# Move of the later-tile modulation pieces from the vector to the scalar engine, with new placement and timing of the projection weight buffers and an earlier third norm

A Trainium2 kernel in raw Bass, reviewed for correctness before it was run.

## The reference

~~~python
import functools
import jax
import jax.numpy as jnp
from jax import lax
import numpy as np
D_MODEL = 1024
BATCH = 1
SEQ = 1024
DEPTH = 1
DEC_BATCH = 8
DEC_SEQ = 4
PAST_LEN = 8192
PAGE_SIZE = 128
D_MIX = D_MODEL
D_ATTN = D_MIX // 2
D_CONV = D_MIX - D_ATTN
HEAD_DIM = 64
N_HEADS = D_ATTN // HEAD_DIM
N_KV_HEADS = 2
GROUP = N_HEADS // N_KV_HEADS
KV_DIM = N_KV_HEADS * HEAD_DIM
WINDOW = 128
ATTN_BLOCK = WINDOW
WIN_BUF = min(WINDOW, PAST_LEN)
CONV_W = 3
IN_SPLITS = (D_ATTN, D_ATTN + KV_DIM, D_ATTN + 2 * KV_DIM,
             D_ATTN + 2 * KV_DIM + D_CONV, D_ATTN + 2 * KV_DIM + 2 * D_CONV)
IN_COLS = D_ATTN + 2 * KV_DIM + 3 * D_CONV
N_ADA = 6
PEER_HEADS = 8
N_KEYS = 128
N_EXPERTS = N_KEYS * N_KEYS
PEER_TOPK = 16
D_KEY = 256
D_HALF = D_KEY // 2
PEER_BLOCK = 256
EPS = 1e-6
NEG_INF = -1e30
kernel_name = 'hymba_conv_swa_peer_step'
def rmsnorm(x, g):
    xf = x.astype(jnp.float32)
    y = xf * lax.rsqrt(jnp.mean(xf * xf, axis=-1, keepdims=True) + EPS)
    return (y * g.astype(jnp.float32)).astype(x.dtype)
def alibi_slopes():
    h = jnp.arange(1, N_HEADS + 1, dtype=jnp.float32)
    return jnp.exp2(-8.0 * h / N_HEADS).reshape(N_KV_HEADS, GROUP)
def attn_core(q, k, v, dist, valid, sinks):
    s = jnp.einsum('nbqkgd,nbskd->nbkgqs', q, k, preferred_element_type=jnp.float32) * (HEAD_DIM ** -0.5)
    s = s - alibi_slopes()[:, :, None, None] * dist[:, None, None]
    s = jnp.where(valid[:, None, None], s, NEG_INF)
    sink = sinks.astype(jnp.float32).reshape(N_KV_HEADS, GROUP)[:, :, None, None]
    m = jnp.maximum(jnp.max(s, axis=-1, keepdims=True), sink)
    p = jnp.exp(s - m)
    w = p / (jnp.sum(p, axis=-1, keepdims=True) + jnp.exp(sink - m))
    o = jnp.einsum('nbkgqs,nbskd->nbqkgd', w, v.astype(jnp.float32))
    return o.astype(q.dtype)
def window_attention_prompt(q, k, v, sinks):
    b, s = q.shape[:2]
    nb = s // ATTN_BLOCK
    qb = q.reshape(b, nb, ATTN_BLOCK, N_KV_HEADS, GROUP, HEAD_DIM)
    def band(t):
        tb = t.reshape(b, nb, ATTN_BLOCK, N_KV_HEADS, HEAD_DIM)
        prev = jnp.pad(tb, ((0, 0), (1, 0), (0, 0), (0, 0), (0, 0)))[:, :-1]
        return jnp.concatenate([prev, tb], axis=2)
    blk = jnp.arange(nb)[:, None, None]
    qpos = blk * ATTN_BLOCK + jnp.arange(ATTN_BLOCK)[None, :, None]
    kpos = (blk - 1) * ATTN_BLOCK + jnp.arange(2 * ATTN_BLOCK)[None, None, :]
    d = qpos - kpos
    valid = (d >= 0) & (d < WINDOW) & (kpos >= 0)
    o = attn_core(qb, band(k), band(v), d.astype(jnp.float32), valid, sinks)
    return o.reshape(b, s, D_ATTN)
def prompt_attend(q, k, v, sinks):
    return window_attention_prompt(q, k, v, sinks), k[:, -WIN_BUF:], v[:, -WIN_BUF:]
def sample_attend(q, k, v, k_buf, v_buf, sinks):
    n, t = q.shape[:2]
    k_all = jnp.concatenate([k_buf.astype(k.dtype), k], axis=1)
    v_all = jnp.concatenate([v_buf.astype(v.dtype), v], axis=1)
    qpos = PAST_LEN + jnp.arange(t)
    kpos = jnp.concatenate([PAST_LEN - WIN_BUF + jnp.arange(WIN_BUF), qpos])
    d = qpos[:, None] - kpos[None, :]
    valid = (d >= 0) & (d < WINDOW) & (kpos[None, :] >= 0)
    o = attn_core(q.reshape(n, 1, t, N_KV_HEADS, GROUP, HEAD_DIM), k_all[:, None], v_all[:, None],
                  d[None].astype(jnp.float32), valid[None], sinks)
    return o.reshape(n, t, D_ATTN), k_all[:, -WIN_BUF:], v_all[:, -WIN_BUF:]
def short_conv(u, prev, w):
    t = u.shape[1]
    up = jnp.concatenate([prev.astype(u.dtype), u], axis=1)
    y = w[0] * up[:, 0:t]
    for j in range(1, CONV_W):
        y = y + w[j] * up[:, j:j + t]
    return y, up[:, -(CONV_W - 1):]
def peer_ffn(h, wq, keys, u_tab, v_tab):
    shape = h.shape
    xt = h.reshape(-1, shape[-1])
    n_tok = xt.shape[0]
    pad = (-n_tok) % PEER_BLOCK
    xb = jnp.pad(xt, ((0, pad), (0, 0))).reshape(-1, PEER_BLOCK, shape[-1])
    n_cand = PEER_TOPK * PEER_TOPK
    def block(xblk):
        q = (xblk @ wq).reshape(PEER_BLOCK, PEER_HEADS, 2, D_HALF)
        sc = jnp.einsum('thpc,hpnc->thpn', q, keys, preferred_element_type=jnp.float32)
        s_top, i_top = lax.top_k(sc, PEER_TOPK)
        cand = (s_top[:, :, 0, :, None] + s_top[:, :, 1, None, :]).reshape(PEER_BLOCK, PEER_HEADS, n_cand)
        cand_idx = (i_top[:, :, 0, :, None] * N_KEYS + i_top[:, :, 1, None, :]).reshape(PEER_BLOCK, PEER_HEADS, n_cand)
        best, pos = lax.top_k(cand, PEER_TOPK)
        experts = jnp.take_along_axis(cand_idx, pos, axis=-1)
        gates = jax.nn.softmax(best, axis=-1)
        act = jax.nn.gelu(jnp.einsum('thkd,td->thk', u_tab[experts], xblk,
                                     preferred_element_type=jnp.float32), approximate=False)
        return jnp.einsum('thk,thkd->td', (gates * act).astype(v_tab.dtype), v_tab[experts])
    y = lax.map(block, xb).reshape(-1, shape[-1])[:n_tok]
    return y.reshape(shape).astype(h.dtype)
def decoder_layer(x, c, conv_prev, attend, norm_mix_g, norm_ffn_g, w_ada, b_ada, w_in, conv_w, w_out,
                  peer_wq, peer_keys, peer_u, peer_v):
    n, t = x.shape[:2]
    mod = jax.nn.silu(c) @ w_ada + b_ada
    sh1, sc1, g1, sh2, sc2, g2 = [m[:, None, :] for m in jnp.split(mod, N_ADA, axis=-1)]
    h = rmsnorm(x, norm_mix_g) * (1 + sc1) + sh1
    q, k, v, bg, cg, hc = jnp.split(h @ w_in, IN_SPLITS, axis=-1)
    z_attn, k_state, v_state = attend(q.reshape(n, t, N_HEADS, HEAD_DIM),
                                      k.reshape(n, t, N_KV_HEADS, HEAD_DIM),
                                      v.reshape(n, t, N_KV_HEADS, HEAD_DIM))
    z_conv, conv_state = short_conv(cg * hc, conv_prev, conv_w)
    z_conv = bg * z_conv
    x = x + g1 * (jnp.concatenate([z_attn, z_conv], axis=-1) @ w_out)
    h2 = rmsnorm(x, norm_ffn_g) * (1 + sc2) + sh2
    x = x + g2 * peer_ffn(h2, peer_wq, peer_keys, peer_u, peer_v)
    return x, k_state, v_state, conv_state
def setup_inputs(seed: int = 0) -> dict:
    key = jax.random.key(seed)
    ks = jax.random.split(key, 20)
    def nrm(k, shape, scale):
        return jax.random.normal(k, shape, jnp.float32) * scale
    return {
        'x_prompt': nrm(ks[0], (BATCH, SEQ, D_MODEL), 1.0),
        'x_sample': nrm(ks[1], (DEC_BATCH, DEC_SEQ, D_MODEL), 1.0),
        'c_prompt': nrm(ks[2], (BATCH, D_MODEL), 1.0),
        'c_sample': nrm(ks[3], (DEC_BATCH, D_MODEL), 1.0),
        'cache_k': nrm(ks[4], (DEPTH, DEC_BATCH, WIN_BUF, N_KV_HEADS, HEAD_DIM), 1.0),
        'cache_v': nrm(ks[5], (DEPTH, DEC_BATCH, WIN_BUF, N_KV_HEADS, HEAD_DIM), 1.0),
        'state_conv': nrm(ks[6], (DEPTH, DEC_BATCH, CONV_W - 1, D_CONV), 1.0),
        'norm_mix_g': 1.0 + nrm(ks[7], (DEPTH, D_MODEL), 0.05),
        'norm_ffn_g': 1.0 + nrm(ks[8], (DEPTH, D_MODEL), 0.05),
        'w_ada': nrm(ks[9], (DEPTH, D_MODEL, N_ADA * D_MODEL), 0.5 * D_MODEL ** -0.5),
        'b_ada': nrm(ks[10], (DEPTH, N_ADA * D_MODEL), 0.01),
        'w_in': nrm(ks[11], (DEPTH, D_MODEL, IN_COLS), D_MODEL ** -0.5),
        'conv_w': nrm(ks[12], (DEPTH, CONV_W, D_CONV), CONV_W ** -0.5),
        'attn_sinks': nrm(ks[13], (DEPTH, N_HEADS), 1.0),
        'w_out': nrm(ks[14], (DEPTH, D_MIX, D_MODEL), D_MIX ** -0.5),
        'peer_wq': nrm(ks[15], (DEPTH, D_MODEL, PEER_HEADS * D_KEY), D_MODEL ** -0.5),
        'peer_keys': nrm(ks[16], (DEPTH, PEER_HEADS, 2, N_KEYS, D_HALF), D_HALF ** -0.5),
        'peer_u': nrm(ks[17], (DEPTH, N_EXPERTS, D_MODEL), D_MODEL ** -0.5),
        'peer_v': nrm(ks[18], (DEPTH, N_EXPERTS, D_MODEL), 1.0),
        'norm_final_g': 1.0 + nrm(ks[19], (D_MODEL,), 0.05),
    }
def reference(x_prompt, x_sample, c_prompt, c_sample, cache_k, cache_v, state_conv,
              norm_mix_g, norm_ffn_g, w_ada, b_ada, w_in, conv_w, attn_sinks, w_out,
              peer_wq, peer_keys, peer_u, peer_v, norm_final_g):
    yp, ys = x_prompt, x_sample
    kp_l, vp_l, cp_l, ks_l, vs_l, cs_l = [], [], [], [], [], []
    for l in range(DEPTH):
        weights = (norm_mix_g[l], norm_ffn_g[l], w_ada[l], b_ada[l], w_in[l], conv_w[l], w_out[l],
                   peer_wq[l], peer_keys[l], peer_u[l], peer_v[l])
        att_p = functools.partial(prompt_attend, sinks=attn_sinks[l])
        att_s = functools.partial(sample_attend, k_buf=cache_k[l], v_buf=cache_v[l], sinks=attn_sinks[l])
        conv0 = jnp.zeros((yp.shape[0], CONV_W - 1, D_CONV), yp.dtype)
        yp, kp, vp, cp = decoder_layer(yp, c_prompt, conv0, att_p, *weights)
        ys, kss, vss, css = decoder_layer(ys, c_sample, state_conv[l], att_s, *weights)
        kp_l.append(kp); vp_l.append(vp); cp_l.append(cp)
        ks_l.append(kss); vs_l.append(vss); cs_l.append(css)
    yp = rmsnorm(yp, norm_final_g)
    ys = rmsnorm(ys, norm_final_g)
    return (yp, ys, jnp.stack(kp_l), jnp.stack(vp_l), jnp.stack(cp_l),
            jnp.stack(ks_l), jnp.stack(vs_l), jnp.stack(cs_l))
_drawn_inputs = setup_inputs
def setup_inputs(seed=0):
    import zlib
    import numpy as np
    out = dict(_drawn_inputs(seed))
    spreads = {}
    factors = {'attn_sinks': 4.31}
    for name, (base, spread) in spreads.items():
        noise = np.random.default_rng([zlib.crc32(name.encode()), seed]).standard_normal(out[name].shape)
        drawn = base * np.exp(spread * noise) if base else spread * noise
        out[name] = jnp.asarray(drawn.astype(out[name].dtype))
    for name, factor in factors.items():
        out[name] = (out[name] * factor).astype(out[name].dtype)
    return out
~~~

## The kernel before

This version passed the check below.

Parts that the change does not touch are left out, as marked.

~~~python
from contextlib import ExitStack
import numpy as np
import concourse.bass as bass
from concourse import mybir
D = 1024
KT = D // 128
SEQ, NS, TS = 1024, 8, 4
NSAMP = NS * TS
T = SEQ + NSAMP
PT = SEQ // 128
TT = PT + 1
AHEAD = 3
DH, NH, NKV = 64, 8, 2
GRP = NH // NKV
WIN = 128
DC = 512
CT = DC // 128
INC = 512 + 256 + 3 * DC
NADA = 6
PH, NK, TOPK = 8, 128, 16
CAND = TOPK * TOPK
GT = 32
GROUPS = T // GT
HU = PH // 2
UNITS = 2 * GROUPS
EPS = 1e-6
NEG = -1e30
LOW = -3.0e38
RING = 8
UB = 2
NU = TOPK // UB
UBUFS = RING // UB
VB = 4
NV = TOPK // VB
VBUFS = RING // VB
# ... lines 36 to 38 left out
ALU = mybir.AluOpType
ACT = mybir.ActivationFunctionType
AX = mybir.AxisListType
def rows_of(t):
    return 128 if t < PT else NSAMP
ORDER = [0, 1, 2, 3, 4, 5] + [base + c for c in range(CT) for base in (6, 10, 14)]
LATER = PT - AHEAD
FIRST = 8 * AHEAD
CA = AHEAD * 128
NA = CA + NSAMP
NB = LATER * 128
HALF = ((0, 384), (384, NB))
EARLY = list(range(AHEAD)) + [PT]
NORMED = EARLY + list(range(AHEAD, PT))
BATCH = (slice(0, len(EARLY)), slice(len(EARLY), TT))
BESIDE = [("VN", 0), ("KN", 0), ("CK", 0), ("S", 0), ("S", 1), ("SA", 0), ("SB", 0), ("P", 0), ("P", 1), ("V", 0), ("S", 2), ("SC", 0),
          ("S", 3), ("SD", 0), ("P", 2), ("SA", 1), ("SB", 1), ("P", 3), ("V", 1), ("S", 4), ("SC", 1), ("S", 5), ("SD", 1), ("P", 4),
          ("P", 5), ("V", 2)]
AFTER = [("UT", 0), ("K", 0), ("K", 1), ("K", 2)]
def woven():
# ... lines 59 to 64 left out
    for t in range(AHEAD, TT):
        parts += [("H0", t), ("H1", t)]
        if t > AHEAD:
            parts.append(("T", t - 1))
    return parts + [("T", TT - 1)]
WOVEN = woven()
PIECES = BESIDE + AFTER + WOVEN
AT = {piece: i for i, piece in enumerate(PIECES)}
EV = [sum(kind != "H0" for kind, _ in PIECES[:i]) for i in range(len(PIECES) + 1)]
BESIDE_AT = {(6 + q // 2, q % 2): [i for i in range(len(BESIDE)) if i * 24 // len(BESIDE) == q] for q in range(24)}
WB = len(BESIDE) + len(AFTER)
LOAD = {"T": 2, "X": 2, "Q": 7, "W": 2, "VN": 1, "KN": 1, "UT": 1, "S": 2, "P": 2, "V": 2, "H0": 7, "H1": 7}
FIT, MOST = 9, (1, 3, 2, 1)
# ... lines 78 to 92 left out
GAPS = gaps()
def gap(n, q):
    return GAPS[n][q] if 0 <= n < len(GAPS) else []
def build(nc, a, out):
    ctx = ExitStack()
    with ctx:
        def sb(name, shape, dt=f32):
            return ctx.enter_context(nc.sbuf_tensor(name, shape, dt))
        def sem(name):
            return ctx.enter_context(nc.semaphore(name))
        mod_d = nc.dram_tensor("mod_d", (1 + NS, NADA * D), f32, kind="Internal").ap()
        x1_d = nc.dram_tensor("x1_d", (T, D), f32, kind="Internal").ap()
        h2T_d = nc.dram_tensor("h2T_d", (PT, 128, D), f32, kind="Internal").ap()
        sc_d = nc.dram_tensor("sc_d", (FIRST, 128, 2 * NK), f32, kind="Internal").ap()
# ... lines 107 to 135 left out
        zq = [R(16640 + D * t, KT, 128) for t in range(PT)] + [R(24832, KT, NSAMP)]
        kT = R(25088, T)
        vnat = R(26144, TT, 128)
        biasP = R(45216, NH, 256)
        S = [R(47264 + 1024 * i, GRP, 256) for i in range(2)]
        PTb = [R(49312 + 1024 * i, 2, 512) for i in range(2)]
        woutA = R(8192, KT, D)
        keysN = [R(0, PH, 128), R(36000, PH, 128)]
        x1A, h2A = [R(27296 + D * i, D) for i in range(AHEAD)], [R(30368 + D * (i % 2), D) for i in range(AHEAD)]
        vecA = [R(32416 + D * i, D) for i in range(3)]
        keysT, keysE = R(16640, 2 * PH, 128), R(44192, PH, 128)
        wqA = [R(45216 + 2048 * i, KT, 256) for i in range(3)]
        qA0, qA12 = R(40096, 2 * PH, 128), R(19712, 2 * PH, 256)
        h2T2 = R(18688, KT, 128)
        stage = [R(38048 + 256 * m, 2, NK) for m in range(6)]
        stages = R(38048, 6, 256)
        stage2 = [R(40096 + 1024 * i, 4, 256) for i in range(2)]
        hTB = R(30368, KT, NB)
        winB = [R(45216 + 1024 * i, KT, 128) for i in range(3)]
        cgB = [R(48288 + NB * i, NB) for i in range(2)]
        acc, vTB = R(49568, NB), R(50208, NB)
        utP = R(50848, DC, p=2)
        uB = R(27296, CT, NB + 2)
        wout = R(27296, KT, D)
        vecB = [R(45216 + D * i, D) for i in range(3)]
        vecS = [R(18688 + D * i, D, p=NSAMP) for i in range(3)]
        x1B, h2B, h2Tst = [R(49312, D), R(25088, D)], R(48288, D), [R(50336, KT, 128), R(26112, KT, 128)]
        wq = R(18688, KT, PH * 256)
        scb = [R(35488 + 256 * i, 2, NK) for i in range(2)]
        dsel = [R(36000 + 512 * i, TOPK, GT) for i in range(2)]
        h2r = R(37024, KT, 128)
        Yp, x2b, g2v, gfv = (R(38048 + D * i, D) for i in range(4))
        cand, cand2 = R(42144, TOPK, TOPK), R(42400, CAND)
        oh, oh2 = R(42656, TOPK, TOPK), R(42912, TOPK, TOPK)
        sc2 = R(42656, 2, NK)
        h2T = [R(43168 + D * i, KT, 128) for i in range(2)]
        qT4 = [R(45216 + 2048 * i, 2 * PH, 128) for i in range(2)]
        g2s = R(49312, D, p=NSAMP)
        fjunk = [R(43168, D), R(44192, D), R(50336, D)]
# ... lines 175 to 183 left out
        cT = sb("cT", [128, KT, 9])
        modT = sb("modT", [128, 2, KT, 9])
        ss, rinv = sb("ss", [128, 3, 2]), sb("rinv", [128, 2])
        ss9, rin9 = sb("ss9", [128, TT]), sb("rin9", [128, 4, TT])
# ... lines 188 to 208 left out
        PS = ctx.enter_context(nc.psum_tensor("PS", [128, 8, 512], f32))
        names = """const_ld table_ld row_ld state_ld cache_ld bias_ld biasS_ld mod_st pe_modT hT_sc cexp_done ct_ps ct_done
            pe_mod mod_ev ss9_done h_done pe_hT hT_ev pe_p2 p2_evA p2_evD conv_step conv_done z_convA z_conv
            piece_pe piece_ev m_done e_done p_done sm_done se_done sp_done ticked q16_done utail_done carried convB_done woutB_ld biasB_ld late_st
            wout_ld vecA_ld x1A_ld vecB_ld vecS_ld keys_ld pe_o x1_done ss4_done h2_done pe_h2T h2T_ev
            pe_qA qA_ev pe_sA sA_ev sc_st vec6_ld x1_ld g2s_ld
            idx_ready exp_done dots_done gelu_done w_ready diag_ready pv_done y_ev y_sum fin_rd fin_ss
# ... lines 216 to 253 left out
        def _(sp):
# ... lines 255 to 308 left out
            for i in range(2):
                sp.dma_start(keysN[i], a["peer_keys"].rearrange("h q n c -> n (h q) c")[:, i * PH:(i + 1) * PH, :]).then_inc(s["keys_ld"], 16)
            sp.wait_ge(s["piece_pe"], len(BESIDE))
            for h in range(3):
# ... lines 313 to 378 left out
        def _(po):
# ... lines 380 to 397 left out
            for name, src in (("k_sample", "cache_k"), ("v_sample", "cache_v")):
                po.dma_start(out[name][:, 0:WIN - TS, :], a[src][:, TS:WIN, :]).then_inc(s["g1_ld"], 16)
            po.wait_ge(s["piece_ev"], EV[AT["KN", 0] + 1])
            for n in range(NS):
                po.dma_start(out["k_sample"][n, WIN - TS:WIN, :], kn8[n * TS:(n + 1) * TS, :]).then_inc(s["g1_ld"], 16)
                po.dma_start(out["v_sample"][n, WIN - TS:WIN, :], vnat[n * TS:(n + 1) * TS, PT, :]).then_inc(s["g1_ld"], 16)
            seq = 0
            def conv(acc, tap, src, gate, c):
                nonlocal seq
                po.tensor_scalar(acc, src(0), cw[:, 0, c:c + 1], None, ALU.mult).then_inc(s["conv_step"], 1)
                for j in (1, 2):
                    po.tensor_scalar(tap, src(j), cw[:, j, c:c + 1], None, ALU.mult).then_inc(s["conv_step"], 1)
                    po.wait_ge(s["conv_step"], seq + 2 * j)
                    po.tensor_tensor(acc, acc, tap, ALU.add).then_inc(s["conv_step"], 1)
                    po.wait_ge(s["conv_step"], seq + 2 * j + 1)
                po.tensor_tensor(gate, gate, acc, ALU.mult).then_inc(s["conv_step"], 1)
# ... lines 414 to 419 left out
            for c in range(CT):
# ... lines 421 to 430 left out
                po.sem_inc(s["conv_done"], 1)
            po.wait_ge(s["piece_ev"], EV[AT["UT", 0] + 1])
            po.dma_start(out["conv_sample"], utS).then_inc(s["g1_ld"], 16)
            po.wait_ge(s["g1_ld"], 16 * NG1)
# ... lines 435 to 484 left out
        def _(pe):
# ... lines 486 to 507 left out
            def piece(i):
# ... lines 509 to 575 left out
                if kind == "Q":
                    pe.wait_ge(*take(wqA_ld, PH - 3 + n))
                    for half in range(2):
                        for t in (1, 2):
# ... lines 580 to 652 left out
            def turn_h2(t):
                pe.wait_ge(s["h2_done"], t + 1)
                for k in range(KT):
                    last = pe.transpose(PS[:, 2 - 2 * t + k // 4, (k % 4) * 128:(k % 4 + 1) * 128], h2A[t][:, k * 128:(k + 1) * 128], ident[:, :])
                last.then_inc(s["pe_h2T"], 1)
            pe.wait_ge(s["wout_ld"], 48)
            pe.wait_ge(s["piece_ev"], EV[len(BESIDE)])
# ... lines 660 to 706 left out
            project(1, 0)
            pe.wait_ge(s["qA_ev"], PH)
            piece(AT["K", 2])
            for m in range(2, 8):
# ... lines 711 to 713 left out
            turn_h2(1)
            pe.wait_ge(s["qA_ev"], PH)
            def queries(t, h):
                i, r = (t - AHEAD) * PH + h, rows_of(t)
# ... lines 718 to 729 left out
            def scores(m):
                t, c, u = m // 8, m // 2 % 4, m % 2
                pe.wait_ge(s["qn_ev"], (t - AHEAD) * PH + HU * u + HU)
                if m > FIRST:
                    pe.wait_ge(s["sn_ev"], m - FIRST)
# ... lines 735 to 789 left out
        def _(ac):
            act_ = ac.activation
            def square_sum(junk, x, r, par, done):
                act_(junk[0:r, :], x, ACT.Square, accum_out=ss[0:r, par, 0:1])
                ac.drain()
                act_(ss[0:r, par, 1:2], ss[0:r, par, 0:1], ACT.Sqrt, scale=1.0 / D, bias=epsb[0:r, :]).then_inc(done, 1)
            for t in EARLY:
                ac.dma_start(xt[t], x_rows(t)).then_inc(x_ld[0], 16)
            ac.wait_ge(s["ct_ps"], 1)
            ac.wait_ge(s["ticked"], 1)
            cps = PS[:, 0, 0:72].rearrange("p (k n) -> p k n", k=KT)
            act_(cexp, cps, ACT.Exp, scale=-1.0).then_inc(s["cexp_done"], 1)
            def squares(b):
                tiles = (EARLY, range(AHEAD, PT))[b]
                ac.wait_ge(x_ld[b], 16 * len(tiles))
                for t in tiles:
# ... lines 806 to 808 left out
                    ac.drain()
                act_(rin9[:, 0, BATCH[b]], ss9[:, BATCH[b]], ACT.Sqrt, scale=1.0 / D, bias=epsb[:, :])
                ac.drain().then_inc(s["ss9_done"], 1)
            squares(0)
# ... lines 813 to 840 left out
            def load_wqA(j):
                h = j % PH
                ac.dma_start(wqA[j % 3], wqv[:, :, h * 256:(h + 1) * 256]).then_inc(wqA_ld[j % 3], 16)
            def load_winB(pos):
                n = 0
                for c0, w in in_cols(ORDER[pos]):
                    ac.dma_start(winB[pos % 3][:, :, n:n + w], wv2[:, :, c0:c0 + w]).then_inc(winB_ld[pos % 3], 16)
                    n += w
            def x1_load(t):
                ac.dma_start(x1B[t % 2][0:rows_of(t), :], x_rows(t)).then_inc(x4_ld[t % 2], 16)
            def x1_store(t, src):
                ac.dma_start(x1_rows(t), src).then_inc(x1_st[t % 2], 16)
            def piece(i):
                kind, n = PIECES[i]
                if kind in ("VN", "KN", "CK", "UT") and n:
                    ac.wait_ge(s["piece_ev"], EV[i + 1])
                    dst, src = {"VN": (out["v_prompt"], vnat[:, PT - 1, :]), "KN": (out["k_prompt"], kn7), "UT": (out["conv_prompt"], utP)}[kind]
                    ac.dma_start(dst, src).then_inc(s["late_st"], 16)
                    if kind == "UT":
                        ac.wait_ge(s["convB_done"], CT)
                        for kv in range(NKV):
                            ac.dma_start(wout[kv * 64:(kv + 1) * 64, 0:4, :],
                                         a["w_out"][kv * 256:(kv + 1) * 256, :].rearrange("(i d) c -> d i c", d=64)).then_inc(s["woutB_ld"], 16)
                        ac.dma_start(wout[:, 4:8, :], a["w_out"][512:1024, :].rearrange("(k p) c -> p k c", p=128)).then_inc(s["woutB_ld"], 16)
                    return
                if kind in ("VN", "KN", "CK", "UT", "H0", "SA", "X"):
                    return
                if kind == "I" and ORDER[n // 2] >= 14:
                    if n % 2 and n // 2 + 3 < len(ORDER):
                        ac.wait_ge(s["piece_pe"], i + 1)
                        load_winB(n // 2 + 3)
                    return
                if kind == "S":
                    ac.wait_ge(s["m_done"], n + 1)
                    par, lo = n % 2, 128 if n < 2 else 0
                    for h in range(GRP):
                        act_(S[par][:, h, lo:256], S[par][:, h, lo:256], ACT.Exp, bias=negm[:, par, h:h + 1],
                             accum_out=rs[:, par, h:h + 1])
                    act_(esk[:, par, :], esk[:, par, :], ACT.Exp).then_inc(s["e_done"], 1)
                    return
                if kind == "SB":
                    return
                if kind == "H1":
                    r = rows_of(n)
                    ac.wait_ge(s["piece_ev"], EV[i + 1])
                    square_sum(zq[min(n, PT - 1)].rearrange("p a b -> p (a b)"), x1B[n % 2][0:r, :], r, n % 2, s["ss4_done"])
                    x1_store(n, x1B[n % 2][0:r, :])
                    if n > AHEAD and n + 1 < TT:
                        ac.wait_ge(x1_st[(n - 1) % 2], 16 * ((n - 1) // 2 + 1))
                        ac.wait_ge(s["h2_done"], n)
                        x1_load(n + 1)
                    if n == 4:
                        ac.wait_ge(s["piece_pe"], i + 1)
                        for v, part in enumerate((2, 4, 3)):
                            for j in range(TS):
                                ac.dma_start(vecS[v][j:NSAMP:TS, :], mod_d[1:9, part * D:(part + 1) * D]).then_inc(s["vecS_ld"], 16)
                    return
                ac.wait_ge(s["piece_pe"], i + 1)
                if kind == "P":
                    if n == 2 * AHEAD:
                        ac.wait_ge(s["late_st"], 16 * 3)
                    for half in ((1,) if n < 2 else (0, 1)):
                        last = act_(PTb[n % 2][:, half, :], PS[:, 6 + half, :], ACT.Copy)
                if kind == "V":
                    last = act_(zq[n][:, 0:4, :], PS[:, 6, :].rearrange("p (i t) -> p i t", i=4), ACT.Copy)
                if kind == "SC":
                    act_(PTc, PS[:, 6, 0:NS * 16].rearrange("p (n c) -> p n c", n=NS), ACT.Copy)
                    last = act_(PTn, PS[0:NSAMP, 7, 0:NS * 16].rearrange("p (n c) -> p n c", n=NS), ACT.Copy)
                if kind == "SD":
                    p = n * 64
                    last = act_(zq[PT][p:p + 64, 0:4, :].rearrange("p i (n t) -> p n i t", n=NS),
                                PS[p:p + 64, 6, 0:NS * 16].rearrange("p (n i t) -> p n i t", n=NS, i=4), ACT.Copy)
                if kind == "K":
                    last = act_(keysE if n == 1 else keysT[:, n // 2 * PH:(n // 2 + 1) * PH, :], PS[:, 6:8, :].rearrange("p b (k c) -> p (b k) c", k=4), ACT.Copy)
                if kind == "Q":
                    last = act_(qA12[:, 2 * ((PH - 3 + n) % PH):2 * ((PH - 3 + n) % PH) + 2, :], PS[:, 6 + n % 2, :].rearrange("p (a b) -> p a b", a=2), ACT.Copy)
                if kind == "W":
                    if n >= 2:
# ... lines 919 to 931 left out
                if kind == "T":
                    r = rows_of(n)
                    dst = h2T2 if n < AHEAD else h2Tst[n % 2] if n < PT else h2TS
                    if AHEAD + 2 <= n < PT:
                        ac.wait_ge(h2T_st[n % 2], 16 * (n // 2 - 1))
                    act_(dst[:, 0:4, :], PS[:, 6, 0:4 * r].rearrange("p (k r) -> p k r", k=4), ACT.Copy)
                    last = act_(dst[:, 4:8, :], PS[:, 7, 0:4 * r].rearrange("p (k r) -> p k r", k=4), ACT.Copy)
                last.then_inc(s["piece_ev"], 1)
                if i and PIECES[i - 1][0] == "SB":
                    ac.wait_ge(s["sm_done"], PIECES[i - 1][1] + 1)
                    act_(SS, SS, ACT.Exp)
                    act_(ses[:, :], ses[:, :], ACT.Exp).then_inc(s["se_done"], 1)
                if kind == "T" and n < PT:
                    ac.wait_ge(s["piece_ev"], EV[i + 1])
                    ac.dma_start(h2T_d[n, :, :].rearrange("p (k c) -> p k c", k=KT), dst).then_inc(h2T_st[n % 2], 16)
                if kind == "Q":
                    if n + 3 < PH:
                        load_wqA(PH + n)
                    if n == PH - 1:
                        for pos in range(3):
                            load_winB(pos)
                if kind == "W":
                    ac.wait_ge(s["piece_ev"], EV[i + 1])
                    ac.dma_start(sc_d[8 + 4 * n:12 + 4 * n, :, :].rearrange("m p c -> p m c"), stage2[n % 2]).then_inc(sc2_st[n % 2], 16)
                if kind == "I" and n % 2 and n // 2 + 3 < len(ORDER):
                    load_winB(n // 2 + 3)
                if kind == "I" and n == 2 * len(ORDER) - 3:
                    ac.dma_start(biasP, a["alibi_p"]).then_inc(s["biasB_ld"], 16)
                if kind == "V" and n == PT - 1:
                    for v, part in enumerate((2, 4, 3)):
                        ac.dma_start(vecB[v], mod_d[0, part * D:(part + 1) * D].partition_broadcast(128)).then_inc(s["vecB_ld"], 16)
                    x1_load(AHEAD)
                    x1_load(AHEAD + 1)
            for pos in range(len(ORDER)):
                for i in BESIDE_AT.get((pos, 0), ()):
                    piece(i)
                if ORDER[pos] < 14:
                    take_projection(pos)
                if pos in (5, 10):
# ... lines 971 to 985 left out
            def take_h2(t):
                ac.wait_ge(s["pe_h2T"], t + 1)
                for half in range(2):
                    last = act_(h2T[t][:, 4 * half:4 * half + 4, :], PS[:, 2 - 2 * t + half, :].rearrange("p (k r) -> p k r", k=4), ACT.Copy)
# ... lines 990 to 997 left out
            def exps(m):
                par = m % 2
                ac.wait_ge(s["idx_ready"], m + 1)
                act_(gex[:, par, :], best[:, par, :], ACT.Exp, bias=nbest[:, par, :],
                     accum_out=gsum[:, par:par + 1]).then_inc(s["exp_done"], 1)
            def take_first_queries(h):
                ac.wait_ge(s["pe_qA"], h + 1)
                act_(qA0[:, 2 * h:2 * h + 2, :], PS[:, 6 + h % 2, 0:256].rearrange("p (a b) -> p a b", a=2), ACT.Copy).then_inc(s["qA_ev"], 1)
                if h + 3 < PH:
                    load_wqA(h + 3)
            def take_first_scores(m):
# ... lines 1009 to 1013 left out
            take_first_scores(0)
            for h in range(HU, PH):
                take_first_queries(h)
            take_first_scores(1)
# ... lines 1018 to 1021 left out
            def take_queries(t, h):
                i, r = (t - AHEAD) * PH + h, rows_of(t)
                ac.wait_ge(s["pe_qn"], i + 1)
                act_(qT4[t % 2][:, 2 * h:2 * h + 2, 0:r], PS[:, 6, 0:2 * r].rearrange("p (a b) -> p a b", a=2), ACT.Copy).then_inc(s["qn_ev"], 1)
# ... lines 1026 to 1032 left out
            def selectors(m):
# ... lines 1034 to 1037 left out
                for k in range(TOPK):
                    last = act_(dsel[par][:, k, :], sel[:, :], ACT.Copy, scale=wgt[:, par, k:k + 1])
                last.then_inc(s["diag_ready"], 1)
            def take_y(g):
# ... lines 1042 to 1091 left out
        def _(ve):
# ... lines 1093 to 1117 left out
            def all_rms(b):
# ... lines 1119 to 1126 left out
                ve.drain()
                ve.tensor_scalar(t, t, -0.5, 1.5, ALU.mult, ALU.add)
                ve.drain()
                ve.tensor_tensor(y, y, t, ALU.mult)
                ve.drain()
            all_rms(0)
            def add_bias(g):
                ve.wait_ge(s["pe_mod"], 8 * (g + 1))
                ve.tensor_tensor(modrow[:, g, :], PS[:, (1, 4, 5)[g], :], brow[:, g, :], ALU.add)
                ve.drain()
                if g != 1:
                    rows = slice(64, 128) if g == 0 else slice(0, 64)
                    ve.scalar_tensor_tensor(modrow[rows, g, :], modrow[rows, g, :], 1.0, grow[rows, :], ALU.add, ALU.mult)
                ve.drain().then_inc(s["mod_ev"], 1)
            def normalise(t):
# ... lines 1142 to 1148 left out
            ve.wait_ge(s["pe_modT"], 1)
            ve.tensor_copy(modT.rearrange("p a (b c) n -> p (a b) c n", b=2),
                           PS[:, 0, :].rearrange("p (c j n) -> p j c n", c=4, j=4)[:, :, :, 0:9])
            ve.drain()
            ve.wait_ge(s["hT_ev"], len(EARLY))
            hs = hT[:, :, CA:NA].rearrange("p k (n t) -> p k n t", n=NS)
            ve.tensor_tensor(hs, hs, modT[:, 1, :, 1:9].unsqueeze(3).to_broadcast([128, KT, NS, TS]), ALU.mult)
            ve.drain()
            ve.tensor_tensor(hs, hs, modT[:, 0, :, 1:9].unsqueeze(3).to_broadcast([128, KT, NS, TS]), ALU.add).then_inc(s["hT_sc"], 1)
            for k in range(KT):
                ve.tensor_scalar(hT[:, k, 0:CA], hT[:, k, 0:CA], modT[:, 1, k, 0:1], modT[:, 0, k, 0:1], ALU.mult, ALU.add).then_inc(s["hT_sc"], 1)
            all_rms(1)
            for t in range(AHEAD, PT):
# ... lines 1162 to 1169 left out
            def later_conv(c):
                ve.drain()
                ve.tensor_scalar(acc, uB[:, c, 0:NB], cw[:, 0, c:c + 1], None, ALU.mult)
                for j in (1, 2):
                    ve.drain()
                    ve.scalar_tensor_tensor(acc, uB[:, c, j:j + NB], cw[:, j, c:c + 1], acc, ALU.mult, ALU.add)
                ve.drain()
                gate = zall[:, AHEAD:PT, 4 + c, :]
                ve.tensor_tensor(gate, gate, acc.rearrange("p (t c) -> p t c", c=128), ALU.mult).then_inc(s["convB_done"], 1)
            def soft2(n):
                par, lo = n % 2, 128 if n < 2 else 0
                ve.wait_ge(s["e_done"], n + 1)
                ve.tensor_tensor(rs[:, par, :], rs[:, par, :], esk[:, par, :], ALU.add)
                ve.drain()
                ve.reciprocal(rs[:, par, :], rs[:, par, :])
# ... lines 1185 to 1187 left out
            def sample_soft2(kv):
                ve.wait_ge(s["se_done"], kv + 1)
                ve.tensor_reduce(sden[:, :], SS, AX.X, ALU.add)
                ve.drain()
                ve.tensor_tensor(sden[:, :], sden[:, :], ses[:, :], ALU.add)
                ve.drain()
                ve.reciprocal(sden[:, :], sden[:, :])
                ve.drain()
                ve.tensor_tensor(SS, SS, sden[:, :].unsqueeze(2).to_broadcast([16, NS, 160]), ALU.mult).then_inc(s["sp_done"], 1)
            def residual(t, bank, x1, g1):
# ... lines 1198 to 1200 left out
                if t >= AHEAD:
                    ve.wait_ge(x4_ld[t % 2], 16 * ((t - AHEAD) // 2 + 1))
                ve.drain()
                return ve.tensor_tensor(x1, x1, ps, ALU.add)
            def norm2(t, h2, x1, scale, shift):
                r = rows_of(t)
                ve.wait_ge(s["ss4_done"], t + 1)
                inv_rms(t % 2, r)
                ve.scalar_tensor_tensor(h2, x1, rinv[0:r, 1:2], scale, ALU.mult, ALU.mult)
                ve.drain()
                ve.tensor_tensor(h2, h2, shift, ALU.add).then_inc(s["h2_done"], 1)
            def piece(i):
                kind, n = PIECES[i]
                before, m = PIECES[i - 1] if i else (None, 0)
                if before == "S":
                    soft2(m)
                if i >= 2 and PIECES[i - 2][0] == "SB":
                    sample_soft2(PIECES[i - 2][1])
                if kind in ("P", "V", "SC", "SD", "K", "H0", "T", "Q", "W") and before != "H1":
                    return
                if kind == "I" and ORDER[n // 2] < 14:
                    return
                if before == "H1":
                    r, v = rows_of(m), vecB if m < PT else vecS
                    if kind == "T":
                        ve.wait_ge(s["piece_pe"], i + 1)
                    norm2(m, h2B[0:r, :], x1B[m % 2][0:r, :], v[1][0:r, :], v[2][0:r, :])
                    return
                ve.wait_ge(s["piece_pe"], i + 1)
                if kind == "VN":
                    lo, hi = (AHEAD, PT) if n else (0, AHEAD)
                    last = ve.tensor_copy(vnat[:, lo:hi, :], PS[:, 6:8, :].rearrange("p b (t c) -> p (b t) c", t=4)[:, 0:hi - lo, :])
                if kind == "X":
                    if n == AHEAD:
                        ve.wait_ge(s["pe_h2T"], 2)
                    for k in range(KT):
                        last = ve.tensor_scalar(hTB[:, k, (n - AHEAD) * 128:(n - AHEAD + 1) * 128], PS[:, 6 + k // 4, (k % 4) * 128:(k % 4 + 1) * 128],
                                                modT[:, 1, k, 0:1], modT[:, 0, k, 0:1], ALU.mult, ALU.add)
                if kind == "KN" and n:
                    last = ve.tensor_copy(kn7, PS[:, 6, 0:128])
                if kind == "I":
                    c, (lo, hi) = ORDER[n // 2] - 14, HALF[n % 2]
                    if n == 16:
                        ve.wait_ge(x1_st[0], 32)
                        ve.wait_ge(x1_st[1], 16)
                    if lo == 0:
                        ve.tensor_copy(uB[:, c, 0:2], carry[:, c, :])
                    ve.tensor_tensor(uB[:, c, 2 + lo:2 + hi], PS[:, 6 + n % 2, 0:hi - lo], cgB[c % 2][:, lo:hi], ALU.mult).then_inc(s["piece_ev"], 1)
                    if hi == NB:
                        later_conv(c)
                    return
                if kind == "KN" and n == 0:
                    ve.tensor_copy(vnat[0:NSAMP, PT, :], PS[0:NSAMP, 6, 0:128])
                    ve.tensor_copy(kn8, PS[0:NSAMP, 6, 128:256])
                    for c in range(CT):
                        ve.tensor_copy(uS[:, c, :, 0:2], PS[:, 7, c * 16:(c + 1) * 16].rearrange("p (n t) -> p n t", n=NS))
                    last = ve.drain()
                if kind == "CK":
                    last = ve.tensor_copy(cKT, PS[:, 6:8, :].rearrange("p b (t c) -> p (b t) c", t=4))
                if kind == "S":
# ... lines 1261 to 1264 left out
                    ve.scalar_tensor_tensor(S[par][:, :, lo:256], ps[:, :, lo:256], DH ** -0.5,
                                            biasP[:, kv * GRP:(kv + 1) * GRP, lo:256], ALU.mult, ALU.add).then_inc(s["piece_ev"], 1)
                    ve.drain()
                    ve.tensor_reduce(mx[:, par, :], S[par][:, :, lo:256], AX.X, ALU.max)
# ... lines 1269 to 1274 left out
                    return
                if kind == "SA":
                    ve.wait_ge(s["biasS_ld"], 16 * (n + 1))
                    last = ve.scalar_tensor_tensor(SS[:, :, 0:128], PS[0:16, 6:8, :].rearrange("p b (n c) -> p (b n) c", n=4), DH ** -0.5,
                                                   biasS[:, :, 0:128], ALU.mult, ALU.add)
                if kind == "SB":
                    ve.scalar_tensor_tensor(SS[:, :, 128:160], PS[0:16, 6, 0:256].rearrange("p (n c) -> p n c", n=NS), DH ** -0.5,
                                            biasS[:, :, 128:160], ALU.mult, ALU.add).then_inc(s["piece_ev"], 1)
                    ve.drain()
                    ve.tensor_reduce(smx[:, :], SS, AX.X, ALU.max)
# ... lines 1285 to 1287 left out
                    ve.tensor_tensor(SS, SS, smx[:, :].unsqueeze(2).to_broadcast([16, NS, 160]), ALU.subtract)
                    ve.tensor_scalar(ses[:, :], smx[:, :], -1.0, sinkS[:, n:n + 1], ALU.mult, ALU.add)
                    ve.drain().then_inc(s["sm_done"], 1)
                    return
                if kind == "UT":
                    last = ve.tensor_copy(utP, PS[0:2, 6, :]) if n else ve.tensor_copy(utS, PS[0:16, 7, :])
                if kind == "H1":
                    r, v = rows_of(n), vecB if n < PT else vecS
                    ve.wait_ge(s["vecB_ld"], 48)
# ... lines 1297 to 1324 left out
            def first_residual(t):
                ve.wait_ge(s["pe_o"], t + 1)
                residual(t, 2 - 2 * (t % 2), x1A[t], vecA[0]).then_inc(s["x1_done"], 1)
            def first_norm(t):
                if t == 2:
                    ve.wait_ge(s["pe_h2T"], 1)
                norm2(t, h2A[t], x1A[t], vecA[1], vecA[2])
            piece(AT["UT", 0])
# ... lines 1333 to 1336 left out
            def top(m, piece):
# ... lines 1338 to 1359 left out
                if piece == 2:
                    ve.tensor_tensor(cand, topv[:, 0, :].unsqueeze(2).to_broadcast([128, TOPK, TOPK]),
                                     topv[:, 1, :].unsqueeze(1).to_broadcast([128, TOPK, TOPK]), ALU.add)
                    ve.drain()
                    ve.tensor_copy(topf[:, :, :], topi[:, :, :])
# ... lines 1365 to 1385 left out
                if piece == 5:
# ... lines 1387 to 1389 left out
                    for p, o in ((0, oh), (1, oh2)):
                        ve.tensor_reduce(ef[:, p, :], o, AX.X, ALU.add)
                    ve.drain()
                    ve.scalar_tensor_tensor(eid[m % 4][:, :], ef[:, 0, :], float(NK), ef[:, 1, :], ALU.mult, ALU.add).then_inc(s["idx_ready"], 1)
            def dots(m, b):
                ve.wait_ge(u_ld[b % UBUFS], 16 * UB * ((m * NU + b) // UBUFS + 1))
                for k in range(b * UB, (b + 1) * UB):
                    last = ve.tensor_tensor_reduce(out=Ur[:, k % RING, :], in0=Ur[:, k % RING, :], in1=hP, scale=1.0, scalar=0.0, op0=ALU.mult,
                                                   op1=ALU.add, accum_out=act[:, m % 2, k:k + 1])
                last.then_inc(s["dots_done"], 1)
            def weight(m):
# ... lines 1401 to 1407 left out
            def gated(f):
# ... lines 1409 to 1416 left out
                ve.drain()
                ve.tensor_tensor(x2b[0:r, :], x2b[0:r, :], ps, ALU.add)
                ve.drain().then_inc(s["fin_rd"], 1)
                ve.sem_inc(s["y_sum"], 1)
# ... lines 1421 to 1423 left out
                inv_rms(2, r)
                ve.scalar_tensor_tensor(x2b[0:r, :], x2b[0:r, :], rinv[0:r, 1:2], gfv[0:r, :], ALU.mult, ALU.mult).then_inc(s["y_out"], 1)
            for part in range(6):
                top(0, part)
            for n in range(UNITS + 2):
                f = PT if n == UNITS + 1 else (n - 9) // 8 if n >= 9 and n % 8 == 1 else None
                after = {2: gap(n, 0), 3: gap(n, 1)[:1], 4: gap(n, 1)[1:], 5: gap(n, 2)[:1], 6: gap(n, 2)[1:], 0: gap(n - 1, 3)}
                if n < UNITS:
                    if n % 2 == 0:
                        ve.wait_ge(s["rep_done"], n // 2 + 1)
                    for b in range(NU):
                        dots(n, b)
                        if n + 1 < UNITS and b < 6:
                            top(n + 1, b)
                        if n == 0 and b == 4:
                            first_residual(1)
                        if n == 0 and b == 6:
                            first_norm(1)
                        if n == 1 and b == 0:
                            first_norm(2)
                        for i in after.get(b, ()):
                            piece(i)
                        if f is not None and b == 5:
                            gated(f)
                    if f is not None:
                        normed(f)
                    if n == 0:
                        first_residual(2)
                    weight(n)
                elif f is not None:
                    gated(f)
                    normed(f)
def constants():
    slopes = [2.0 ** -(h + 1) for h in range(NH)]
    d = np.arange(128)[:, None] + 128 - np.arange(256)[None, :]
    ok = (d >= 0) & (d < WIN)
    alibi_p = np.stack([np.where(ok, -sl * d, NEG) for sl in slopes], 1).astype(np.float32)
    alibi_s = np.full((16, NKV, NS, 160), NEG, np.float32)
    for kv in range(NKV):
        for i in range(GRP):
            for t in range(TS):
                for n in range(NS):
                    sl, row = slopes[kv * GRP + i], i * TS + t
                    for key in range(128 + TS):
                        dist = 128 + t - key
                        if 0 <= dist < WIN:
                            alibi_s[row, kv, n, key if key < 128 else 128 + n * TS + key - 128] = -sl * dist
    return {"ident": np.eye(128, dtype=np.float32), "sel": np.tile(np.eye(NSAMP, dtype=np.float32), (4, 1)),
            "iota": np.tile(np.arange(TOPK, dtype=np.float32), (128, 1)), "alibi_p": alibi_p,
            "alibi_s": alibi_s.reshape(16, NKV, NS * 160)}
_SHAPES = {
    "x_prompt": (SEQ, D), "x_sample": (NSAMP, D), "c_prompt": (1, D), "c_sample": (NS, D), "cache_k": (NS, WIN, 128),
    "cache_v": (NS, WIN, 128), "state_conv": (2 * NS, DC), "norm_mix_g": (D,), "norm_ffn_g": (D,), "w_ada": (D, NADA * D),
    "b_ada": (NADA * D,), "w_in": (D, INC), "conv_w": (3, DC), "attn_sinks": (NH,), "w_out": (D, D),
    "peer_wq": (D, PH * 256), "peer_keys": (PH, 2, NK, 128), "peer_u": (NK * NK, D), "peer_v": (NK * NK, D),
    "norm_final_g": (D,),
}
_OUTS = {
# ... lines 1482 to 1486 left out
def kernel(**inputs):
# ... lines 1488 to 1494 left out
    a = {n[3:]: nc.dram_tensor(n, v.shape, _mybir.dt.from_np(v.dtype), kind="ExternalInput").ap() for n, v in arrays.items()}
    out = {n: nc.dram_tensor(f"out_{n}", shape, _mybir.dt.float32, kind="ExternalOutput").ap() for n, (shape, _) in _OUTS.items()}
# ... lines 1497 to 1500 left out
~~~

## The change

The change relieves the vector engine while the later prompt tiles are woven in between the expert units. The `X` pieces, which scale and shift transposed tiles out of PSUM into `hTB`, become scalar-engine `Identity` activations with per-partition scale and bias. The three `winB` buffers are rearranged so that `winB[0]` lies in a part of `wqA` that frees up sooner, and their first loads go out one at a time during the `Q` and `W` pieces. `first_norm(2)` moves to the end of unit 0 so that the pieces that need tile 2 can start sooner.

~~~diff
--- before.py
+++ after.py
@@ -150,9 +150,9 @@
         stage = [R(38048 + 256 * m, 2, NK) for m in range(6)]
         stages = R(38048, 6, 256)
         stage2 = [R(40096 + 1024 * i, 4, 256) for i in range(2)]
         hTB = R(30368, KT, NB)
-        winB = [R(45216 + 1024 * i, KT, 128) for i in range(3)]
+        winB = [R(47264, KT, 128), R(45216, KT, 128), R(46240, KT, 128)]
         cgB = [R(48288 + NB * i, NB) for i in range(2)]
         acc, vTB = R(49568, NB), R(50208, NB)
         utP = R(50848, DC, p=2)
         uB = R(27296, CT, NB + 2)
@@ -862,9 +862,9 @@
                             ac.dma_start(wout[kv * 64:(kv + 1) * 64, 0:4, :],
                                          a["w_out"][kv * 256:(kv + 1) * 256, :].rearrange("(i d) c -> d i c", d=64)).then_inc(s["woutB_ld"], 16)
                         ac.dma_start(wout[:, 4:8, :], a["w_out"][512:1024, :].rearrange("(k p) c -> p k c", p=128)).then_inc(s["woutB_ld"], 16)
                     return
-                if kind in ("VN", "KN", "CK", "UT", "H0", "SA", "X"):
+                if kind in ("VN", "KN", "CK", "UT", "H0", "SA"):
                     return
                 if kind == "I" and ORDER[n // 2] >= 14:
                     if n % 2 and n // 2 + 3 < len(ORDER):
                         ac.wait_ge(s["piece_pe"], i + 1)
@@ -895,8 +895,14 @@
                             for j in range(TS):
                                 ac.dma_start(vecS[v][j:NSAMP:TS, :], mod_d[1:9, part * D:(part + 1) * D]).then_inc(s["vecS_ld"], 16)
                     return
                 ac.wait_ge(s["piece_pe"], i + 1)
+                if kind == "X":
+                    if n == AHEAD:
+                        ac.wait_ge(s["pe_h2T"], 2)
+                    for k in range(KT):
+                        last = act_(hTB[:, k, (n - AHEAD) * 128:(n - AHEAD + 1) * 128], PS[:, 6 + k // 4, (k % 4) * 128:(k % 4 + 1) * 128],
+                                    ACT.Identity, scale=modT[:, 1, k, 0:1], bias=modT[:, 0, k, 0:1])
                 if kind == "P":
                     if n == 2 * AHEAD:
                         ac.wait_ge(s["late_st"], 16 * 3)
                     for half in ((1,) if n < 2 else (0, 1)):
@@ -946,11 +952,14 @@
                     ac.dma_start(h2T_d[n, :, :].rearrange("p (k c) -> p k c", k=KT), dst).then_inc(h2T_st[n % 2], 16)
                 if kind == "Q":
                     if n + 3 < PH:
                         load_wqA(PH + n)
+                    if n == PH - 3:
+                        load_winB(0)
                     if n == PH - 1:
-                        for pos in range(3):
-                            load_winB(pos)
+                        load_winB(1)
+                if kind == "W" and n == 1:
+                    load_winB(2)
                 if kind == "W":
                     ac.wait_ge(s["piece_ev"], EV[i + 1])
                     ac.dma_start(sc_d[8 + 4 * n:12 + 4 * n, :, :].rearrange("m p c -> p m c"), stage2[n % 2]).then_inc(sc2_st[n % 2], 16)
                 if kind == "I" and n % 2 and n // 2 + 3 < len(ORDER):
@@ -1215,9 +1224,9 @@
                 if before == "S":
                     soft2(m)
                 if i >= 2 and PIECES[i - 2][0] == "SB":
                     sample_soft2(PIECES[i - 2][1])
-                if kind in ("P", "V", "SC", "SD", "K", "H0", "T", "Q", "W") and before != "H1":
+                if kind in ("P", "V", "SC", "SD", "K", "H0", "T", "Q", "W", "X") and before != "H1":
                     return
                 if kind == "I" and ORDER[n // 2] < 14:
                     return
                 if before == "H1":
@@ -1229,14 +1238,8 @@
                 ve.wait_ge(s["piece_pe"], i + 1)
                 if kind == "VN":
                     lo, hi = (AHEAD, PT) if n else (0, AHEAD)
                     last = ve.tensor_copy(vnat[:, lo:hi, :], PS[:, 6:8, :].rearrange("p b (t c) -> p (b t) c", t=4)[:, 0:hi - lo, :])
-                if kind == "X":
-                    if n == AHEAD:
-                        ve.wait_ge(s["pe_h2T"], 2)
-                    for k in range(KT):
-                        last = ve.tensor_scalar(hTB[:, k, (n - AHEAD) * 128:(n - AHEAD + 1) * 128], PS[:, 6 + k // 4, (k % 4) * 128:(k % 4 + 1) * 128],
-                                                modT[:, 1, k, 0:1], modT[:, 0, k, 0:1], ALU.mult, ALU.add)
                 if kind == "KN" and n:
                     last = ve.tensor_copy(kn7, PS[:, 6, 0:128])
                 if kind == "I":
                     c, (lo, hi) = ORDER[n // 2] - 14, HALF[n % 2]
@@ -1438,18 +1441,17 @@
                         if n == 0 and b == 4:
                             first_residual(1)
                         if n == 0 and b == 6:
                             first_norm(1)
-                        if n == 1 and b == 0:
-                            first_norm(2)
                         for i in after.get(b, ()):
                             piece(i)
                         if f is not None and b == 5:
                             gated(f)
                     if f is not None:
                         normed(f)
                     if n == 0:
                         first_residual(2)
+                        first_norm(2)
                     weight(n)
                 elif f is not None:
                     gated(f)
                     normed(f)
~~~

## The check

The check is the build for the chip, then a run in the instruction-level simulator with its race detector on. The run must end, and the outputs must be finite and agree with the reference within bounds. The ways it can end:

A. it passes
B. a data race: two accesses to the same memory (SBUF, PSUM or DRAM) that nothing orders, a PSUM bank conflict among them
C. a semaphore race: a wait that different increments can meet, or an increment or clear that is not ordered with a wait and can change what the wait sees
D. deadlock or hang: instructions wait on each other for ever, whether the build finds the cycle, the simulator stops, or the run times out
E. NaN or inf turns up in an output or on the way
F. wrong values: finite, but they differ from the reference by more than the check allows
G. a read of memory that was never written or still holds another tile's data, or an access out of bounds
H. the build refuses the kernel: no space, an operand or instruction that the hardware rules do not allow, or a check of the builder such as low-precision accumulation
I. the chip stops the program with an error

## The review, before the run

**Early winB loads against wqA.** `Q` piece n uses `wqA` slot (5+n)%3, so Q5 is the last reader of slot 1 (47264..49312), Q6 of slot 2, and Q7 of slot 0 (45216..47264).
- `load_winB(0)` after Q5 goes to 47264..48288. ACT has waited `piece_pe` for Q5, and the last `load_wqA` is j=12, in slot 0. Safe.
- `load_winB(1)` after Q7 goes to 45216..46240. Safe.
- `load_winB(2)` at W1 goes to 46240..47264. `W` needs all eight heads, so it follows Q7. Safe.
- The `winB_ld[pos % 3]` counts do not change.

**Later reuse of winB.** Position p reloads slot p%3 only after `piece_pe` of the second half of p-3. This is unchanged and safe within `winB` itself.

**winB against biasP.** This is the place that deserves the least trust.
- `biasP = R(45216, NH, 256)` covers 45216..47264. It is reloaded under `if kind == "I" and n == 2 * len(ORDER) - 3`.
- `len(ORDER)` is 6 + 12 = 18, so n = 33, the second half of position 16. Position 17 (pieces I34 and I35) has not run yet.
- Position 17 uses slot 17 % 3 = 2. In the old layout that slot was 47264..48288, just past `biasP`. Positions 15 and 16 held slots 0 and 1, exactly the region that `biasP` takes over.
- In the new list slot 2 is `R(46240, KT, 128)`, 46240..47264, the upper half of `biasP` (heads 4 to 7). The trigger and address of the `biasP` load are unchanged.
- ACT emits I33's `piece_ev` and at once issues `ac.dma_start(biasP, a["alibi_p"])`. Its only relevant wait is `piece_pe` for I33. The PE then runs I34 and I35, reading `winB[2]` while the DMA writes it.
- The load of `winB(17)`, issued after position 14, also writes those bytes, and ACT never waits for it. The DMA page of the Trainium skill says that a shared queue does not order two DMAs.
- The detector should report the DMA write against the matmul read, or the two DMA writes. Otherwise the last hc block would be projected with ALiBi values, some of them -1e30.

**X on ACT.**
- `last` falls through to `last.then_inc(s["piece_ev"], 1)`, and VE now returns early for `X`. There is still one increment per piece, so `EV` still holds.
- `X` fills both banks 6 and 7, and ACT waits `piece_pe` before it reads them.
- `modT` was written by VE long before, ahead of VE signals that ACT has since consumed.
- `hTB` (30368..35488) covers `h2A` and `vecA`. X3's `piece_pe` follows T2, which needs `h2_done` 3, the last operation of `first_norm(2)`. `pe_h2T` 2 covers `h2A[1]`. Safe.
- `Identity` with [128,1] scale and bias computes the same affine. The shapes match.

**first_norm(2) earlier.** VE now waits for `ss4_done` 3 before `weight(0)`. If ACT ran `selectors(0)` (which needs `w_ready`) before the square sum of tile 2, the two engines would block each other. ACT's order there is not shown. `first_residual(2)` already stood before `weight(0)`, which suggests that ACT takes the square sum near the gelu. This risk stays open. The wait on `pe_h2T` 1 protects the shared `h2A[0]`/`h2A[2]` slot.

**Other regions.** `S[0]` at 47264 now lies over the slot of position 15, which is finished earlier than before. `keysE` ends at 45216 and `cgB` starts at 48288, so `winB` touches neither.

Chances: A 4%, B 79%, C 2%, D 8%, E 1%, F 4%, G 1%, H 1%, I 0%.

Forecast: B

## The result

The version failed with a data race.

~~~text
RaceCondition: Single-core race (core 0)
WRITE(arena) without proper synchronization with prior op WRITE(arena) that updates winB_ld2 to 112, but this WRITE only waited on winB_ld2 >= 96. Both are SDMA packets (numbered per (queue, engine) ring, over the whole run, in the order their producers registered them): prior is packets on HWDGE queue of Activation (qActDynamicHW) engines 0,1,2,3,4,5,6,7,8,9,10,11,12,13,14,15 (#51 on engine 0); current is packets on HWDGE queue of Activation (qActDynamicHW) engines 0,1,2,3,4,5,6,7,8,9,10,11,12,13,14,15 (#52 on engine 0): same ring (engine 0), but no packet from #51 up to (not including) #52 c [cut]
Prior Instruction I-14773 : ACT DMACopy wait:S[piece_pe]>=78 out=[dt.float32@arena_set+46240:[[51360, 128], [128, 8], [1, 128]]] in=[dt.float32@in_w_in_set+2176:[[2304, 128], [294912, 8], [1, 128]]] queue=qActDynamicHW mode=Copy oob_is_err=True cce_op=AluOpType.bypass single_packet=False ant_dge_precooked=True  update:S[winB_ld2]+=16
Current Instruction I-14806 : ACT DMACopy out=[dt.float32@arena_set+45216:[[51360, 128], [1, 2048]]] in=[dt.float32@in_alibi_p_set:[[2048, 128], [1, 2048]]] queue=qActDynamicHW mode=Copy oob_is_err=True cce_op=AluOpType.bypass single_packet=False ant_dge_precooked=True  update:S[biasB_ld]+=16
~~~

## The repair

A later version passed the same check. Against the failing version:

~~~diff
--- before.py
+++ after.py
@@ -130,34 +130,34 @@
         win = [R(35488 + 1024 * i, KT, 128) for i in range(4)]
         SS, biasS = R(39584, NS, 160, p=16), R(40864, NS, 160, p=16)
         PTc, PTn = R(42144, NS, 16), R(42656, NS, 16, p=NSAMP)
         cKT, cVn, cKn = R(43168, NS, 128), R(44192, NS, 128), R(49312, NS, 128)
         stn = R(50336, DC, p=16)
         zall = R(16640, PT, KT, 128)
         zq = [R(16640 + D * t, KT, 128) for t in range(PT)] + [R(24832, KT, NSAMP)]
         kT = R(25088, T)
         vnat = R(26144, TT, 128)
-        biasP = R(45216, NH, 256)
-        S = [R(47264 + 1024 * i, GRP, 256) for i in range(2)]
+        biasP = R(46240, NH, 256)
+        S = [R(48288, GRP, 256), R(45216, GRP, 256)]
         PTb = [R(49312 + 1024 * i, 2, 512) for i in range(2)]
         woutA = R(8192, KT, D)
         keysN = [R(0, PH, 128), R(36000, PH, 128)]
         x1A, h2A = [R(27296 + D * i, D) for i in range(AHEAD)], [R(30368 + D * (i % 2), D) for i in range(AHEAD)]
         vecA = [R(32416 + D * i, D) for i in range(3)]
         keysT, keysE = R(16640, 2 * PH, 128), R(44192, PH, 128)
         wqA = [R(45216 + 2048 * i, KT, 256) for i in range(3)]
         qA0, qA12 = R(40096, 2 * PH, 128), R(19712, 2 * PH, 256)
         h2T2 = R(18688, KT, 128)
         stage = [R(38048 + 256 * m, 2, NK) for m in range(6)]
         stages = R(38048, 6, 256)
         stage2 = [R(40096 + 1024 * i, 4, 256) for i in range(2)]
         hTB = R(30368, KT, NB)
-        winB = [R(47264, KT, 128), R(45216, KT, 128), R(46240, KT, 128)]
+        winB = [R(47264, KT, 128), R(46240, KT, 128), R(45216, KT, 128)]
         cgB = [R(48288 + NB * i, NB) for i in range(2)]
         acc, vTB = R(49568, NB), R(50208, NB)
         utP = R(50848, DC, p=2)
         uB = R(27296, CT, NB + 2)
         wout = R(27296, KT, D)
         vecB = [R(45216 + D * i, D) for i in range(3)]
         vecS = [R(18688 + D * i, D, p=NSAMP) for i in range(3)]
         x1B, h2B, h2Tst = [R(49312, D), R(25088, D)], R(48288, D), [R(50336, KT, 128), R(26112, KT, 128)]
         wq = R(18688, KT, PH * 256)
~~~

## Which parts matter

Each of these was run through the same check:

- only the part of the repair at lines 139 to 140 (from `biasP = R(45216, NH, 256)`) of the failing version: failed with a data race, as before
- only the part of the repair at lines 154 to 154 (from `winB = [R(47264, KT, 128), R(45216, KT, 128), R(46240, KT, 128)]`) of the failing version: failed with a data race, as before

## Why

The fault is the new order of addresses in `winB = [R(47264, KT, 128), R(45216, KT, 128), R(46240, KT, 128)]`. The region `biasP = R(45216, NH, 256)` and the trigger of its reload were left as they were.

`biasP` covers 2048 columns, 45216..47264. The scalar engine reloads it under `if kind == "I" and n == 2 * len(ORDER) - 3`. `ORDER` has 6 + 12 = 18 entries, so n is 33, the second half of position 16. Position 17 has not run yet.

Position 17 uses slot 17 % 3 = 2. Before the change slot 2 was 47264..48288, just above `biasP`; the region held only slots 0 and 1, whose last users are positions 15 and 16. The wait for piece I33 showed both of them finished. After the change slot 2 is 46240..47264, the half of `biasP` that holds heads 4 to 7, and it is still in use.

The message names this pair. The prior instruction writes `arena_set+46240` from `in_w_in_set+2176`. Column 2176 is the last 128 of `INC` = 2304, the hc block of position 17. It is issued by `load_winB(n // 2 + 3)` after position 14. The current instruction writes 2048 columns at `arena_set+45216` from `in_alibi_p_set`.

The scalar engine does not wait on `winB_ld` in the printed lines. What it knows of that semaphore comes through `piece_pe`. At I33 the tensor engine has run position 14, the last slot 2 position so far, which fits the 96 in the message. The load of position 17 brings 112, and nothing before the bias load has shown that it landed. The tensor engine's wait lines are left out, so this reading of 96 is inferred. In the printed lines nothing orders its reads of `winB[2]` for I34 and I35 with the bias load either, though this message does not report them.

The repair moves both sides. `biasP` becomes 46240..48288. `winB` becomes 47264, 46240 and 45216, so slots 0 and 1 lie under `biasP` again and slot 2 lies outside it. `S` moves to 48288 and 45216, because the new `biasP` would cover the old `S[0]` at 47264..48288. Slot 2 now lies under `S[1]`, as it lay under `S[0]` before the change.

The two partial runs show that both parts are needed:
- With the `biasP` and `S` lines alone, slot 2 stays at 46240, and the new `biasP` starts there.
- With the `winB` line alone, slot 2 moves to 45216, where the old `biasP` starts.

Both failed with a data race. Their messages are not printed, so the exact pairs there are read from the addresses.

This is a cure, since the bytes of position 17 and of `biasP` no longer meet. The order of the early loads is kept: slot 0 stays in `wqA[1]`, and slots 1 and 2 stay in `wqA[0]`.

The `X` move, the staggered `load_winB` calls and the earlier `first_norm(2)` are unchanged in the version that passed, so none of them is at fault. Delaying the `biasP` load until position 17 is done would also separate the accesses by the same reasoning (not run). The evidence does not show whether the outputs would have been wrong in the failing run.

## On a chip

It could do harm on a chip. The Trainium skill's page "DMA: Bandwidth & Descriptors" says that two DMAs on one queue are not ordered in their writes and that only the completion semaphore shows data has landed. By the code, ALiBi values could replace the weights of position 17 before or while the tensor engine reads them, or late weights could overwrite the bias of heads 4 to 7; how often this would happen is not shown.

## The review in hindsight

The review named the fault and chose the right letter. The deciding step was to set the trigger of the bias load against the slot of the last position: n = 33 is the second half of position 16, "Position 17 uses slot 17 % 3 = 2", and that slot is now "46240..47264, the upper half of `biasP`". It also foresaw "the two DMA writes" as one of the reports to expect, and that is the pair in the message.

It went past the first loads, which the change visibly retimed, to a region whose own line the change does not touch.

The open doubt about `first_norm(2)` and `weight(0)` came to nothing: the repaired version keeps that order and passed. The statement that "X3's `piece_pe` follows T2" was entered as safe although the lines that order those pieces are left out; no run contradicts it.

## What to carry to other kernels

When the slots of a rotating buffer are permuted inside a hand-laid arena, work out which trip uses each slot last, and list every other region that overlaps the slot's new address. A load that takes over part of the ring may rely on one particular slot staying outside it, even though its own line does not change. Two DMAs on one queue give no order between their writes, so check what makes the later one wait for the earlier one's completion, and separately what makes it wait for every engine that still has to read the earlier data.
